# A change to a kernel

A Trainium2 kernel in Tile. Each change is traced through the code before it is run; then its result is given, and at the end why.

## The inputs

From the reference program:

~~~python
D_MODEL = 1024
BATCH = 1
SEQ = 1024
DEPTH = 2
DEC_BATCH = 1
DEC_SEQ = 64
PAST_LEN = 512
CHUNK = 64
EPS = 1e-6
SSD_HEADS = 16
SSD_HEAD_DIM = 64
SSD_INNER = SSD_HEADS * SSD_HEAD_DIM
SSD_GROUPS = 2
SSD_STATE = 128
SSD_CONV = 4
SSD_CONV_DIM = SSD_INNER + 2 * SSD_GROUPS * SSD_STATE
SC_WIDTH = 1024
SC_CONV = 3
AB_PROJ = SSD_INNER + SSD_CONV_DIM + SSD_HEADS + 3 * SC_WIDTH
AB_OUT = SSD_INNER + SC_WIDTH
LRU_WIDTH = 1024
LRU_HEADS = 4
LRU_BW = LRU_WIDTH // LRU_HEADS
LRU_CONV = 4
LRU_C = 8.0
D_FF = 2816
FFN_CONV = 3
kernel_name = "hybrid_ssd_shortconv_rglru_stream_step"
~~~

The reference program's inputs, by name, type and shape:

~~~text
x_prompt: float32 [1, 1024, 1024]
x_sample: float32 [1, 64, 1024]
state_ssd_conv: float32 [1, 3, 1536]
state_ssd: float32 [1, 16, 64, 128]
state_sconv: float32 [1, 2, 1024]
state_lru_conv: float32 [1, 3, 1024]
state_lru: float32 [1, 1024]
state_ffn_conv: float32 [2, 1, 2, 2816]
norm_mix: float32 [2, 1024]
norm_ffn: float32 [2, 1024]
norm_final: float32 [1024]
ab_w_in: float32 [1024, 5648]
ssd_conv_w: float32 [4, 1536]
ssd_conv_b: float32 [1536]
ssd_dt_bias: float32 [16]
ssd_a_log: float32 [16]
ssd_d: float32 [16]
ssd_norm: float32 [1024]
sc_conv_w: float32 [3, 1024]
sc_conv_b: float32 [1024]
ab_w_out: float32 [2048, 1024]
lru_w_in: float32 [1024, 2048]
lru_conv_w: float32 [4, 1024]
lru_conv_b: float32 [1024]
lru_wa: float32 [4, 256, 256]
lru_ba: float32 [4, 256]
lru_wx: float32 [4, 256, 256]
lru_bx: float32 [4, 256]
lru_lambda: float32 [1024]
lru_w_out: float32 [1024, 1024]
ffn_w_in: float32 [2, 1024, 5632]
ffn_conv_w: float32 [2, 3, 2816]
ffn_conv_b: float32 [2, 2816]
ffn_w_out: float32 [2, 2816, 1024]
~~~

## The kernel

This version passes the check below. Parts that the changes do not touch are left out, as marked.

~~~python
import numpy as np
import concourse.bacc as bacc
import concourse.bass as bass
import concourse.tile as tile
from concourse import mybir
from concourse.bass_utils import run_bass_kernel_spmd
F = mybir.dt.float32
R = mybir.dt.float32r
AF = mybir.ActivationFunctionType
OP = mybir.AluOpType
P = 128
D = 1024
KT = D // P
L = 1024
LS = 64
PAD = 4
S0 = L + PAD
T = S0 + LS
NB = 3
BL = T // NB
NCH = L // P
H = 16
FT = 22
EPS = 1e-6
CONVS = {"ssd": (12, 4), "sc": (8, 3), "lru": (8, 4), "ffn0": (FT, 3), "ffn1": (FT, 3)}
def columns():
    at, n = {}, 0
    for k in ("mix0", "mix1", "fn0", "fn1", "fin", "ssdn"):
        at[k] = n
        n += KT
# ... lines 31 to 34 left out
        at[k] = n
        n += c
    return at, n
AT, NPAR = columns()
def b3(t):
    return t[:, 0:T].rearrange("p (b n) -> p b n", b=NB)
def program(nc, tc, a, ctx):
    V, S, G, TE = nc.vector, nc.scalar, nc.gpsimd, nc.tensor
    const = ctx.enter_context(tc.tile_pool(name="const", bufs=1))
    sl = ctx.enter_context(tc.tile_pool(name="sl", bufs=1))
    wp = ctx.enter_context(tc.tile_pool(name="wp", bufs=1))
    sm = ctx.enter_context(tc.tile_pool(name="sm", bufs=1))
    pm = ctx.enter_context(tc.tile_pool(name="pm", bufs=2, space=bass.MemoryType.PSUM))
    pa = ctx.enter_context(tc.tile_pool(name="pa", bufs=2, space=bass.MemoryType.PSUM))
    dram = ctx.enter_context(tc.tile_pool(name="dram", bufs=1, space=bass.MemoryType.DRAM))
    n_of = {}
    def slot(tag, bufs, dt=F, cols=T):
        n_of[tag] = n_of.get(tag, 0) + 1
        return sl.tile([P, cols], dt, tag=tag, bufs=bufs, name=f"{tag}{n_of[tag]}")
    def xg(dt=R, cols=T):
        return slot("xg", 24, dt, cols)
    def xr(dt=F, cols=T):
        return xg(dt, cols)
    def ring(dt=F, cols=T):
        return slot("ring", 8, dt, cols)
    def wk(cols=T):
        return slot("wk", 5, F, cols)
    def conv_buffer():
        return slot("wk", 5, F, T + PAD)
    def small(shape, tag, bufs=1, dt=F):
        n_of[tag] = n_of.get(tag, 0) + 1
        return sm.tile(shape, dt, tag=tag, bufs=bufs, name=f"{tag}{n_of[tag]}")
    def psum():
        n_of["pm"] = n_of.get("pm", 0) + 1
        return pm.tile([P, NB, 512], F, tag="pm", name=f"pm{n_of['pm']}")
    def aux():
        n_of["pa"] = n_of.get("pa", 0) + 1
        return pa.tile([P, 4, P], F, tag="pa", name=f"pa{n_of['pa']}")
    def scratch(name, shape):
        return dram.tile(shape, F, name=name, tag=name)
    par = const.tile([P, NPAR], F, name="par")
    nc.scalar.dma_start(par, a["par"])
    idm = const.tile([P, 2, P], F, name="idm")
    nc.scalar.dma_start(idm, a["idm"])
    ident, tri = idm[:, 0], idm[:, 1]
    ones = const.tile([P, P], F, name="ones")
    G.memset(ones, 1.0)
    eps = const.tile([P, 1], F, name="eps")
    G.memset(eps, EPS)
    def col(key, i=0, n=1, rows=P):
        return par[0:rows, AT[key] + i:AT[key] + i + n]
    half = CONVS["ssd"][0] * (CONVS["ssd"][1] + 1)
    V.tensor_scalar_mul(col("ssd_w", 0, half), col("ssd_w", 0, half), 0.5)
    V.tensor_scalar_mul(col("ba", 0, 16), col("ba", 0, 16), 0.5)
    keep = {k: const.tile([P, n, 2, w - 1], F, name="keep_" + k) for k, (n, w) in CONVS.items()}
    keep_lru = const.tile([P, 8, 2], F, name="keep_lru")
    def weights(src):
        out = []
        n = n_of["w"] = n_of.get("w", 0) + 1
        raws = wp.tile([P, 1024], F, tag="raw", bufs=2, name=f"raw{n}")
        nc.sync.dma_start(raws, src)
        for i in range(2):
            n = n_of["w"] = n_of.get("w", 0) + 1
            raw = raws[:, i * 512:(i + 1) * 512]
            h = wp.tile([P, 512], R, tag="wh", bufs=6, name=f"wh{n}")
            l = wp.tile([P, 512], R, tag="wl", bufs=5, name=f"wl{n}")
            S.activation(h, raw, AF.Copy)
            V.tensor_sub(l, raw, h.bitcast(F))
            out.append((h, l))
        return out
    def piece(w, j):
        at = slice(j % 4 * P, (j % 4 + 1) * P)
        return w[j // 4][0][:, at], w[j // 4][1][:, at]
    between, ticks = [], {"n": 0}
    def step():
        if between:
            try:
                next(between[0])
            except StopIteration:
                between.pop(0)
    def tick():
        ticks["n"] += 1
        if ticks["n"] % 2 == 0 or len(between) > 1:
            step()
    def rest():
        while between:
            step()
    def product(ps, terms):
        n = len(terms) * 3
        i = 0
        for (wh, wl), (xh, xl) in terms:
            for w, x in ((wh, xh), (wl, xh), (wh, xl)):
                for b in range(NB):
                    TE.matmul(ps[:, b, 0:BL], w, x[:, b * BL:(b + 1) * BL], start=i == 0, stop=i == n - 1)
                i += 1
            tick()
    ahead, split_last = {}, {}
    def prefetch(key):
        ahead[key] = weights(a[key[0]][key[1:]])
    def project(key, xs):
        if key not in ahead:
            prefetch(key)
        w = ahead.pop(key)
        ps = psum()
        product(ps, [(piece(w, k), xs[k]) for k in range(KT)])
        return ps[:, :, 0:BL]
    def split(src, make):
        h, l = make(R), make(R)
        S.activation(h, src, AF.Copy)
        V.tensor_sub(l, src, h.bitcast(F))
        return h, l
    def split_scaled(src, scale, make):
        h, l = make(R), make(R)
        S.activation(h, src, AF.Copy, scale=scale)
        split_last[0] = V.scalar_tensor_tensor(l, src, scale, h.bitcast(F), op0=OP.mult, op1=OP.subtract).ins
        return h, l
    def sum_square(ss, src, first, by=V):
        if first:
            S.activation(ss, src, AF.Square)
        else:
            sq = wk()
            S.activation(sq, src, AF.Square)
            by.tensor_add(ss, ss, sq)
    def rms(ss, width):
        v, r, out = wk(), wk(), ss
        for b in range(NB):
            at = slice(b * BL, (b + 1) * BL)
            ps = aux().rearrange("p a b -> p (a b)")[:, 0:BL]
            TE.matmul(ps, ones, ss[:, at], start=True, stop=True)
            rstd(ps, v[:, at], r[:, at], out[:, at], width)
        return out
    def rstd(sums, v, r, out, width):
        S.activation(r, sums, AF.Abs_reciprocal_sqrt, bias=eps, scale=1.0 / width)
        V.tensor_scalar(v, sums, 1.0 / width, EPS, op0=OP.mult, op1=OP.add)
        S.activation(out, r, AF.Square)
        V.scalar_tensor_tensor(out, out, -0.5, v, op0=OP.mult, op1=OP.mult)
        V.scalar_tensor_tensor(out, out, 1.5, r, op0=OP.add, op1=OP.mult)
    def history(cb, kind, i):
        n = CONVS[kind][1] - 1
        G.memset(cb[:, 0:PAD], 0.0)
        G.tensor_copy(cb[:, PAD + S0 - n:PAD + S0], col(kind + "_h", i * n, n))
    def conv(cb, kind, i, out):
        w = CONVS[kind][1]
        history(cb, kind, i)
        G.tensor_copy(keep[kind][:, i, 0], cb[:, PAD + L - w + 1:PAD + L])
        G.tensor_copy(keep[kind][:, i, 1], cb[:, PAD + T - w + 1:PAD + T])
        at = PAD - w + 1
        S.activation(out, cb[:, at:at + T], AF.Identity, bias=col(kind + "_b", i), scale=col(kind + "_w", i * w))
        for k in range(1, w):
            V.scalar_tensor_tensor(out, cb[:, at + k:at + k + T], col(kind + "_w", i * w + k), out, op0=OP.mult, op1=OP.add)
    def softplus(x, tmp1, tmp2):
        S.activation(tmp1, x, AF.Abs)
        V.tensor_scalar_min(tmp1, tmp1, 80.0)
        S.activation(tmp2, tmp1, AF.Exp, scale=-1.0)
# ... lines 189 to 194 left out
        S.activation(ln, tmp1, AF.Ln)
        V.scalar_tensor_tensor(tmp1, tmp1, -1.0, tmp2, op0=OP.add, op1=OP.subtract)
        V.tensor_sub(ln, ln, tmp1)
        V.scalar_tensor_tensor(x, x, 0.0, ln, op0=OP.max, op1=OP.add)
    def chunk(xs, ws, XR, done=None, order=range(KT)):
        for m in order:
            ps = psum()
            product(ps, [(piece(w, m), x) for w, x in zip(ws, xs)])
            V.tensor_add(b3(XR[m]), b3(XR[m]), ps[:, :, 0:BL])
            if done:
                done(m)
    class Next:
        def __init__(self, XR, key, make=None, spill=None):
            self.XR, self.key, self.xs, self.spill = XR, key, [], spill
        order = range(KT)
        def operands(self, m):
            self.xs.append(split_scaled(self.XR[m], col(self.key, m), xg))
        def __call__(self, m):
            self.operands(m)
            if self.spill is not None:
                nc.gpsimd.dma_start(self.spill[m], self.XR[m])
            if m == 0:
                self.ss = slot("ss", 2)
            sum_square(self.ss, self.XR[m], m == 0, G)
        def rs(self):
            return rms(self.ss, D)
    HK = KT // 2
    B = [slice(b * BL, (b + 1) * BL) for b in range(NB)]
    PLACE = {"b11": (0, 0), "b21": (0, 1), "b22": (0, 2), "t1": (1, 0), "t2": (1, 1), "t3": (1, 2), "t4": (2, 0), "k0": (2, 1), "k1": (2, 2)}
    class Pairs(Next):
        order = [m for k in range(HK) for m in (k, k + HK)]
        def operands(self, m):
            if m < HK:
                return
            x0, x1 = self.XR[m - HK], self.XR[m]
            w0, w1 = col(self.key, m - HK), col(self.key, m)
            ts, tu = wk(), wk()
            u, t4 = tu[:, B[0]], tu[:, B[1]]
            h, l = zip(*[(xg(), xg()) for _ in range(3)])
            def scaled(i, b, n, x, w, at):
                to = slice(b * BL, (b + n) * BL)
                S.activation(h[i][:, to], x[:, at], AF.Copy, scale=w)
                V.scalar_tensor_tensor(l[i][:, to], x[:, at], w, h[i][:, to].bitcast(F), op0=OP.mult, op1=OP.subtract)
            S.activation(u, x0[:, B[0]], AF.Copy, scale=w0)
            V.scalar_tensor_tensor(ts[:, B[0]], x0[:, B[1]], w0, u, op0=OP.mult, op1=OP.subtract)
            V.scalar_tensor_tensor(ts[:, B[1]], x1[:, B[1]], w1, ts[:, B[0]], op0=OP.mult, op1=OP.subtract)
            V.scalar_tensor_tensor(t4, x1[:, B[0]], w1, ts[:, B[1]], op0=OP.mult, op1=OP.subtract)
            V.tensor_sub(ts[:, B[2]], ts[:, B[1]], u)
            S.activation(h[2][:, B[0]], t4, AF.Copy)
            V.tensor_sub(l[2][:, B[0]], t4, h[2][:, B[0]].bitcast(F))
            scaled(2, 1, 1, x0, w0, B[2])
            scaled(2, 2, 1, x1, w1, B[2])
            S.activation(h[1], ts, AF.Copy)
            V.tensor_sub(l[1], ts, h[1].bitcast(F))
            scaled(0, 0, 1, x0, w0, B[0])
            scaled(0, 1, 2, x1, w1, slice(0, 2 * BL))
            self.xs.append((h, l))
        def part(self, name, k):
            i, b = PLACE[name]
            h, l = self.xs[k]
            return h[i][:, B[b]], l[i][:, B[b]]
    def seven_weights(key0, key1):
        out = []
        raws = []
        for key in (key0, key1):
            n = n_of["w"] = n_of.get("w", 0) + 1
            raw = wp.tile([P, 1024], F, tag="raw", bufs=2, name=f"raw{n}")
            nc.sync.dma_start(raw, a[key[0]][key[1:]])
            raws.append(raw)
        r0, r1 = raws
        lo, hi = slice(0, 512), slice(512, 1024)
        def ready(raw):
            h, l = ring(R, 1024), ring(R, 1024)
            S.activation(h, raw, AF.Copy)
            V.tensor_sub(l, raw, h.bitcast(F))
            out.append((h, l))
        ready(r1)
        V.tensor_add(r1[:, hi], r1[:, lo], r1[:, hi])
        V.tensor_sub(r1[:, lo], r0[:, lo], r1[:, lo])
        ready(r1)
        ready(r0)
        V.tensor_sub(r0[:, lo], r1[:, hi], r0[:, lo])
        V.tensor_sub(r0[:, hi], r0[:, hi], r0[:, lo])
        ready(r0)
        return out
    def seven(ws, X, put, plain):
        ta, tb = psum(), psum()
        pw, pv1, pv0 = ta[:, 0, 0:BL], ta[:, 1, 0:BL], ta[:, 2, 0:BL]
        px, py, pz = tb[:, 0, 0:BL], tb[:, 1, 0:BL], tb[:, 2, 0:BL]
        def mul(ps, terms, first=True):
            n = len(terms) * HK * 3
            i = 0
            for w, half, name in terms:
                for k in range(HK):
                    at = slice((half * HK + k) * P, (half * HK + k + 1) * P)
                    wh, wl = w[0][:, at], w[1][:, at]
                    xh, xl = X.part(name, k)
                    for wx, x in ((wh, xh), (wl, xh), (wh, xl)):
                        TE.matmul(ps, wx, x, start=first and i == 0, stop=i == n - 1, skip_group_check=True)
                        i += 1
        def held(ps):
            n = n_of["cp"] = n_of.get("cp", 0) + 1
            t = wp.tile([P, BL], F, tag="wh", bufs=6, name=f"cp{n}")
            S.activation(t, ps, AF.Copy)
            return t
        a2, s31, a1, s24 = ws
        mul(pw, [(a2, 1, "t4")])
        mul(pv1, [(a2, 0, "k0"), (a2, 1, "k1")])
        w = held(pw)
        mul(pz, [(s31, 1, "t1")])
        plain(1, pv1)
        mul(px, [(a1, 0, "b11")])
        p5 = held(pz)
        mul(pv0, [(a1, 0, "k0"), (a1, 1, "k1")])
        p1 = held(px)
        mul(py, [(a1, 1, "b21")])
        plain(0, pv0)
        mul(px, [(s24, 0, "t2")], False)
        put(0, 0, py, p1)
        mul(pz, [(s24, 1, "b22")], False)
        u2 = held(px)
        mul(px, [(s31, 0, "t3")], False)
        put(0, 1, pz, u2)
        put(1, 0, px, w)
        put(1, 1, px, p5)
    def chunks(n, produce, w_out, XR, done, after):
        tiles = {}
        def flush(i):
            ws = [weights(w_out[i]), weights(w_out[i + 1])]
            if i + 2 == n and after:
                after()
            use = [tiles.pop(i), tiles.pop(i + 1)]
            if i + 2 == n and not after:
                done(use, ws)
            else:
                chunk(use, ws, XR, *((done, done.order) if i + 2 == n else ()))
        for i in range(n):
            tiles[i] = produce(i)
            if i % 2 == 0 and 2 <= i < n - 2:
                flush(i - 2)
        flush(n - 4)
        flush(n - 2)
    w_in = "ab_in"
    xin, XGs = [], []
    for k in range(KT):
        t = xr()
        nc.sync.dma_start(t, a["x"][:, k])
        xin.append(t)
        XGs.append(split_scaled(t, col("mix0", k), xg))
        if k == 0:
            raw_dt = wp.tile([P, 512], F, tag="raw", bufs=2, name="raw_dt")[:, 0:3 * H * KT].rearrange("p (k n) -> p k n", k=KT)
            w_dt = wp.tile([P, 512], R, tag="wh", bufs=6, name="w_dt")[:, 0:3 * H * KT].rearrange("p (k n) -> p k n", k=KT)
            nc.sync.dma_start(raw_dt, a["w_dt"])
            S.activation(w_dt, raw_dt, AF.Copy)
            V.tensor_sub(w_dt[:, :, 2 * H:], raw_dt[:, :, 2 * H:], w_dt[:, :, 0:H].bitcast(F))
        if k == 2:
            prefetch((w_in, 5))
    ss = slot("ss", 2)
    with tc.issue_after(split_last[0]):
        for k in range(KT):
            sum_square(ss, xin[k], k == 0)
    ps = psum()
# ... lines 357 to 367 left out
    RS = rms(ss, D)
    at_d = scratch("at_d", [H, T])
    al_d = scratch("al_d", [H, NCH + 1])
    t1, t2, t3, At, Mk = ring(), ring(), ring(), ring(), ring()
# ... lines 372 to 387 left out
    V.tensor_tensor_scan(At[r16], Mk[r16], t1[r16], 0.0, op0=OP.mult, op1=OP.add)
# ... lines 389 to 398 left out
    def by_token():
        for _ in range(16):
            yield
        for src, dst in ((At, at_t), (dt16, dt_t)):
# ... lines 403 to 414 left out
        S.activation(cd, cd, AF.Exp)
    def silu_conv(i, ps, make):
        cb = conv_buffer()
        V.tensor_mul(b3(cb[:, PAD:]), ps, b3(RS))
# ... lines 419 to 424 left out
    def group_bc(g):
        bt = silu_conv(8 + g, project((w_in, 2 * g), XGs), xr)
        ct = silu_conv(10 + g, project((w_in, 1 + 2 * g), XGs), xr)
        return bt, ct
# ... lines 429 to 450 left out
    ssz = {}
    def heads(i, xs, zz):
        h0 = 2 * i
        Ra, Rb, Re = ring(), ring(), ring()
# ... lines 455 to 462 left out
        def by_head(t, n, c0, rows=P):
            return t[0:rows, c0:c0 + n, h0:h0 + 2].unsqueeze(3).to_broadcast([rows, n, 2, 64])
        def four(t):
            return t.rearrange("p c (h d) -> p c h d", h=2)
# ... lines 467 to 541 left out
        V.scalar_tensor_tensor(zz, zz, 0.5, xs, op0=OP.mult, op1=OP.mult)
# ... lines 543 to 556 left out
        S.activation(t, zz, AF.Tanh, scale=0.5)
        V.scalar_tensor_tensor(zz, t, 1.0, zz, op0=OP.add, op1=OP.mult)
# ... lines 559 to 561 left out
        ps = project((w_in, 20 + 3 * i), XGs)
# ... lines 563 to 566 left out
        ps = project((w_in, 21 + 3 * i), XGs)
        cb = conv_buffer()
# ... lines 569 to 571 left out
        ps = project((w_in, 22 + 3 * i), XGs)
# ... lines 573 to 580 left out
        xs = silu_conv(i, project((w_in, 4 + 2 * i), XGs), ring)
# ... lines 582 to 586 left out
    RS2 = {}
    def residual(src):
        out = []
        for m in Pairs.order:
            t = ring()
            nc.gpsimd.dma_start(t, src(m))
            out.append((m, t))
        return [t for _, t in sorted(out, key=lambda x: x[0])]
    XR = residual(lambda m: a["x"][:, m])
    def ab_tile(i):
        y = wk()
        if i < 8:
            nc.gpsimd.dma_start(y, ysc_d[i])
        else:
            nc.gpsimd.dma_start(y, yz_d[i - 8])
            V.scalar_tensor_tensor(y, y, col("ssdn", i - 8), RS2[0], op0=OP.mult, op1=OP.mult)
        if i == 6:
            rest()
            RS2[0] = rms(ssz[0], D)
        return split(y, xg)
    def ffn(layer, X, done, after):
        kind = f"ffn{layer}"
        h_d = scratch(f"h_d{layer}", [FT, P, T])
        RS = X.rs()
        two = slice(0, 2 * BL)
        def gate(p):
            cbs = [conv_buffer(), conv_buffer()]
            gs = []
            def put(m, b, ps, t):
                V.tensor_add(cbs[m][:, PAD + b * BL:PAD + (b + 1) * BL], ps, t)
                if b == 1:
                    cb = cbs[m][:, PAD:]
                    V.tensor_mul(cb[:, two], cb[:, two], RS[:, two])
                    g = wk()
                    conv(cbs[m], kind, 2 * p + m, g)
                    S.activation(g, g, AF.Gelu_apprx_tanh)
                    V.tensor_mul(g, g, RS)
                    gs.append(g)
            def plain(m, ps):
                V.tensor_mul(cbs[m][:, PAD + 2 * BL:PAD + T], ps, RS[:, B[2]])
            return put, plain, gs
        def up(p, gs):
            us = [wk(), wk()]
            def put(m, b, ps, t):
                V.tensor_add(us[m][:, B[b]], ps, t)
                if b == 1:
                    V.tensor_mul(us[m][:, two], us[m][:, two], gs[m][:, two])
                    nc.gpsimd.dma_start(h_d[2 * p + m], us[m])
            def plain(m, ps):
                V.tensor_mul(us[m][:, B[2]], ps, gs[m][:, B[2]])
            return put, plain
        groups = [(p, u) for p in range(FT // 2) for u in range(2)]
        def ready(g):
            p, u = g
            return seven_weights(*[("f_in", layer, 2 * (2 * p + m) + u) for m in range(2)])
        ws = X.first
        gs = None
        for n, (p, u) in enumerate(groups):
            nw = ready(groups[n + 1]) if n + 1 < len(groups) else None
            if u == 0:
                put, plain, gs = gate(p)
            else:
                put, plain = up(p, gs)
            seven(ws, X, put, plain)
            ws = nw
        XR = residual(lambda m: X.spill[m])
        done.XR = XR
        def h_tile(f):
            h = wk()
            nc.gpsimd.dma_start(h, h_d[f])
            return split(h, xg)
        chunks(FT, h_tile, a["f_out"][layer], XR, done, after)
        return XR
    def first_weights(X, layer):
        def make():
            X.first = seven_weights(("f_in", layer, 0), ("f_in", layer, 2))
        return make
    nxt = Pairs(XR, "fn0", spill=scratch("xa_d", [KT, P, T]))
    chunks(16, ab_tile, a["ab_out"], XR, nxt, first_weights(nxt, 0))
    x_d = scratch("x_d", [KT, P, T])
    last, nxt = nxt, Next(None, "mix1", spill=x_d)
    ffn(0, last, nxt, lambda: prefetch(("lru_in", 8)))
    XGs = nxt.xs
    sp = small([P, 8], "sp")
    u1, u2, u3 = small([P, 8], "u1"), small([P, 8], "u2"), small([P, 8], "u3")
    with tc.issue_after(split_last[0]):
        V.tensor_scalar_mul(sp, col("lam", 0, 8), -1.0)
    softplus.ln = u3
    softplus(sp, u1, u2)
# ... lines 676 to 679 left out
    state = {}
# ... lines 681 to 689 left out
            V.tensor_mul(b3(cb[:, PAD:]), ps, b3(state["rs"]))
# ... lines 691 to 699 left out
            V.tensor_mul(b3(g), ps, b3(state["rs"]))
# ... lines 701 to 703 left out
    def gates(hd, xb, sx, nx):
        ax = weights(a["lru_ax"][hd])
        def part(o):
            ps = psum()
            product(ps, [(piece(ax, 4 * k + o), sx[k]) for k in range(2)])
            return ps[:, :, 0:BL]
        us = []
# ... lines 711 to 717 left out
        gs = gate_tiles(hd)
# ... lines 719 to 748 left out
    XR = residual(lambda m: x_d[m])
    def c_tile(i):
        g = wk()
        nc.gpsimd.dma_start(g, hs_d[i])
        return split(g, xg)
    nxt = Pairs(XR, "fn1", spill=scratch("xb_d", [KT, P, T]))
    chunks(8, c_tile, a["lru_out"], XR, nxt, first_weights(nxt, 1))
    class Finish:
        XR = None
        def __call__(self, xs, ws):
            finish(xs, ws, self.XR)
    def finish(xs, ws, XR):
        ss = slot("ss", 2)
        RS = slot("ss", 2)
        blocks = [slice(b * BL, (b + 1) * BL) for b in range(NB)]
        sqs, ys = [xg(F) for _ in range(KT)], [xg(F) for _ in range(KT)]
        def accumulate(b, ms):
            at = blocks[b]
            ps = psum()
            for j, m in enumerate(ms):
                i = 0
                for w, (xh, xl) in zip(ws, xs):
                    wh, wl = piece(w, m)
                    for wx, x in ((wh, xh), (wl, xh), (wh, xl)):
                        TE.matmul(ps[:, j, 0:BL], wx, x[:, at], start=i == 0, stop=i == 5)
                        i += 1
            for j, m in enumerate(ms):
                V.tensor_add(XR[m][:, at], XR[m][:, at], ps[:, j, 0:BL])
                S.activation(sqs[m][:, at], XR[m][:, at], AF.Square)
                if b < NB - 1 and m:
                    G.tensor_add(ss[:, at], (ss if m > 1 else sqs[0])[:, at], sqs[m][:, at])
        def chain(b):
            at = blocks[b]
            pt = aux().rearrange("p a b -> p (a b)")[:, 0:BL]
            if b < NB - 1:
                TE.matmul(pt, ones, ss[:, at], start=True, stop=True)
            else:
                for m in range(KT):
                    TE.matmul(pt, ones, sqs[m][:, at], start=m == 0, stop=m == KT - 1)
            v, r = wk(), wk()
            rstd(pt, v[:, at], r[:, at], RS[:, at], D)
        def results(b):
            at = blocks[b]
            on_pool = (1, 4, 7) if b < NB - 1 else ()
            for m in on_pool:
                S.activation(ys[m][:, at], XR[m][:, at], AF.Copy, scale=col("fin", m))
            for m in range(KT):
                y = ys[m][:, at]
                if m in on_pool:
                    G.tensor_mul(y, y, RS[:, at])
                else:
                    V.scalar_tensor_tensor(y, XR[m][:, at], col("fin", m), RS[:, at], op0=OP.mult, op1=OP.mult)
                (nc.gpsimd if m in on_pool else nc.sync).dma_start(a["o_y"][:, m, at], y)
        thirds = (range(0, 3), range(3, 6), range(6, KT))
        for b in range(NB):
            for k, ms in enumerate(thirds):
                accumulate(b, ms)
                if b == 1 and k == 1:
                    chain(0)
        chain(1)
        results(0)
        chain(2)
        results(1)
        results(2)
# ... lines 813 to 816 left out
def tiles_of(w):
    m = w.shape[1] // P
    return np.ascontiguousarray(w.reshape(KT, P, m, P).transpose(2, 1, 0, 3).reshape(m, P, KT * P))
# ... lines 820 to 824 left out
def layout(x):
# ... lines 826 to 830 left out
    par = np.zeros((P, NPAR), np.float32)
    def put(key, v):
        v = np.asarray(v).reshape(v.shape[0], -1)
        par[0:v.shape[0], AT[key]:AT[key] + v.shape[1]] = v
    for key, v in (("mix0", x["norm_mix"][0]), ("mix1", x["norm_mix"][1]), ("fn0", x["norm_ffn"][0]), ("fn1", x["norm_ffn"][1]),
                   ("fin", x["norm_final"]), ("ssdn", x["ssd_norm"])):
        put(key, by_partition(v))
    for key, w, b, st in (("ssd", x["ssd_conv_w"], x["ssd_conv_b"], x["state_ssd_conv"][0]),
                          ("sc", x["sc_conv_w"], x["sc_conv_b"], x["state_sconv"][0]),
                          ("lru", x["lru_conv_w"], x["lru_conv_b"], x["state_lru_conv"][0]),
                          ("ffn0", x["ffn_conv_w"][0], x["ffn_conv_b"][0], x["state_ffn_conv"][0, 0]),
                          ("ffn1", x["ffn_conv_w"][1], x["ffn_conv_b"][1], x["state_ffn_conv"][1, 0])):
# ... lines 843 to 864 left out
    z, xs, bb, cc = tiles_of(w[:, 0:1024]), tiles_of(w[:, 1024:2048]), tiles_of(w[:, 2048:2304]), tiles_of(w[:, 2304:2560])
    gb, gc, sh = tiles_of(w[:, 2576:3600]), tiles_of(w[:, 3600:4624]), tiles_of(w[:, 4624:5648])
    parts.append(np.stack([bb, cc], 1).reshape(4, P, 1024))
    parts.append(np.stack([xs, z], 1).reshape(16, P, 1024))
    parts.append(np.stack([gc, sh, gb], 1).reshape(24, P, 1024))
    out["ab_in"] = np.concatenate(parts)
    wo = x["ab_w_out"].reshape(16, P, D)
    out["ab_out"] = np.concatenate([wo[8:], wo[:8]])
    out["lru_in"] = tiles_of(x["lru_w_in"])
    ax = np.stack([x["lru_wa"], x["lru_wx"]], 2).reshape(4, 2, P, 512)
    out["lru_ax"] = np.ascontiguousarray(ax.transpose(0, 2, 1, 3).reshape(4, P, 1024))
    out["lru_out"] = np.ascontiguousarray(x["lru_w_out"].reshape(8, P, D))
    fi = x["ffn_w_in"]
    out["f_in"] = np.stack([np.stack([tiles_of(fi[l][:, :2816]), tiles_of(fi[l][:, 2816:])], 1).reshape(2 * FT, P, 1024) for l in range(2)])
    out["f_out"] = np.ascontiguousarray(x["ffn_w_out"].reshape(2, FT, P, D))
    return out
OUTS = {"o_y": (P, KT, T), "o_p_ssd": (P, 8, P), "o_s_ssd": (P, 8, P), "o_lru": (P, 16)}
# ... lines 882 to 884 left out
    def states(name):
        s = r["o_" + name].reshape(P, 16, 64)
        return np.ascontiguousarray(s.transpose(1, 2, 0))[None]
# ... lines 888 to 892 left out
    kc, ks, kl, f0, f1 = (kept(k) for k in ("ssd", "sc", "lru", "ffn0", "ffn1"))
# ... lines 894 to 897 left out
def build(nc, arrays):
    from contextlib import ExitStack
    ap = {k: nc.dram_tensor(k, v.shape, F, kind="ExternalInput").ap() for k, v in arrays.items()}
    for k, s in OUTS.items():
        ap[k] = nc.dram_tensor(k, s, F, kind="ExternalOutput").ap()
    with tile.TileContext(nc) as tc, ExitStack() as ctx:
        program(nc, tc, ap, ctx)
# ... lines 905 to 911 left out
~~~

## The check

Each version is built for the chip and then run in the instruction-level simulator with its race detector on. The run must end, and the outputs must be finite and agree with the reference within bounds. A version can fail by a data race, a semaphore race, a deadlock, NaN or inf, wrong values, a read of memory that it has not written, or a refusal by the build. The simulator fills memory that was never written with NaN and refuses most reads of bytes that still belong to an earlier tile. Tile gives a tile its slot at its first write; tiles of one tag take their slots in the order in which the code first writes them, while other ready work may be reordered; a deadlock over slots is found when the kernel is built.

## Change 1, to the kernel above

~~~diff
--- before.py
+++ after.py
@@ -18,6 +18,8 @@
 T = S0 + LS
 NB = 3
 BL = T // NB
+SB = 428
+RB = T - 2 * SB
 NCH = L // P
 H = 16
 FT = 22
@@ -50,11 +52,16 @@
     n_of = {}
     def slot(tag, bufs, dt=F, cols=T):
         n_of[tag] = n_of.get(tag, 0) + 1
-        return sl.tile([P, cols], dt, tag=tag, bufs=bufs, name=f"{tag}{n_of[tag]}")
-    def xg(dt=R, cols=T):
-        return slot("xg", 24, dt, cols)
+        full = 3 * SB if tag == "x2" else cols
+        return sl.tile([P, full], dt, tag=tag, bufs=bufs, name=f"{tag}{n_of[tag]}")[:, 0:cols]
+    def x0(dt=R, cols=T):
+        return slot("x0", 8, dt, cols)
+    def x1(dt=R, cols=T):
+        return slot("x1", 8, dt, cols)
+    def x2(dt=R, cols=T):
+        return slot("x2", 8, dt, cols)
     def xr(dt=F, cols=T):
-        return xg(dt, cols)
+        return x2(dt, cols)
     def ring(dt=F, cols=T):
         return slot("ring", 8, dt, cols)
     def wk(cols=T):
@@ -96,8 +103,8 @@
         for i in range(2):
             n = n_of["w"] = n_of.get("w", 0) + 1
             raw = raws[:, i * 512:(i + 1) * 512]
-            h = wp.tile([P, 512], R, tag="wh", bufs=6, name=f"wh{n}")
-            l = wp.tile([P, 512], R, tag="wl", bufs=5, name=f"wl{n}")
+            h = wp.tile([P, 512], R, tag="wh", bufs=4, name=f"wh{n}")
+            l = wp.tile([P, 512], R, tag="wl", bufs=4, name=f"wl{n}")
             S.activation(h, raw, AF.Copy)
             V.tensor_sub(l, raw, h.bitcast(F))
             out.append((h, l))
@@ -143,24 +150,26 @@
         S.activation(h, src, AF.Copy)
         V.tensor_sub(l, src, h.bitcast(F))
         return h, l
-    def split_scaled(src, scale, make):
-        h, l = make(R), make(R)
+    def split_scaled(src, scale):
+        h, l = x0(R), x1(R)
         S.activation(h, src, AF.Copy, scale=scale)
         split_last[0] = V.scalar_tensor_tensor(l, src, scale, h.bitcast(F), op0=OP.mult, op1=OP.subtract).ins
         return h, l
-    def sum_square(ss, src, first, by=V):
+    def sum_square(ss, src, first):
         if first:
             S.activation(ss, src, AF.Square)
         else:
             sq = wk()
             S.activation(sq, src, AF.Square)
-            by.tensor_add(ss, ss, sq)
-    def rms(ss, width):
-        v, r, out = wk(), wk(), ss
+            V.tensor_add(ss, ss, sq)
+    def rms(ss, width, more=None):
+        v, r, out = wk(), wk(), ss if more is None else more
         for b in range(NB):
             at = slice(b * BL, (b + 1) * BL)
             ps = aux().rearrange("p a b -> p (a b)")[:, 0:BL]
-            TE.matmul(ps, ones, ss[:, at], start=True, stop=True)
+            TE.matmul(ps, ones, ss[:, at], start=True, stop=more is None)
+            if more is not None:
+                TE.matmul(ps, ones, more[:, at], start=False, stop=True)
             rstd(ps, v[:, at], r[:, at], out[:, at], width)
         return out
     def rstd(sums, v, r, out, width):
@@ -196,154 +205,265 @@
         V.scalar_tensor_tensor(tmp1, tmp1, -1.0, tmp2, op0=OP.add, op1=OP.subtract)
         V.tensor_sub(ln, ln, tmp1)
         V.scalar_tensor_tensor(x, x, 0.0, ln, op0=OP.max, op1=OP.add)
-    def chunk(xs, ws, XR, done=None, order=range(KT)):
-        for m in order:
-            ps = psum()
-            product(ps, [(piece(w, m), x) for w, x in zip(ws, xs)])
-            V.tensor_add(b3(XR[m]), b3(XR[m]), ps[:, :, 0:BL])
-            if done:
-                done(m)
     class Next:
-        def __init__(self, XR, key, make=None, spill=None):
+        order = range(KT)
+        ss = None
+        def __init__(self, XR, key, spill=None):
             self.XR, self.key, self.xs, self.spill = XR, key, [], spill
-        order = range(KT)
         def operands(self, m):
-            self.xs.append(split_scaled(self.XR[m], col(self.key, m), xg))
+            self.xs.append(split_scaled(self.XR[m], col(self.key, m)))
         def __call__(self, m):
             self.operands(m)
             if self.spill is not None:
                 nc.gpsimd.dma_start(self.spill[m], self.XR[m])
-            if m == 0:
-                self.ss = slot("ss", 2)
-            sum_square(self.ss, self.XR[m], m == 0, G)
+            if self.ss is None:
+                self.ss, self.n = [slot("ss", 2), slot("ss", 2)], 0
+            if self.n < 2:
+                S.activation(self.ss[self.n], self.XR[m], AF.Square)
+            else:
+                sq = wk()
+                S.activation(sq, self.XR[m], AF.Square)
+                nc.gpsimd.dma_start(self.ss[self.n % 2], sq, accum_op=OP.add)
+            self.n += 1
         def rs(self):
-            return rms(self.ss, D)
+            return rms(self.ss[0], D, self.ss[1])
     HK = KT // 2
-    B = [slice(b * BL, (b + 1) * BL) for b in range(NB)]
-    PLACE = {"b11": (0, 0), "b21": (0, 1), "b22": (0, 2), "t1": (1, 0), "t2": (1, 1), "t3": (1, 2), "t4": (2, 0), "k0": (2, 1), "k1": (2, 2)}
+    B = [slice(0, SB), slice(SB, 2 * SB), slice(2 * SB, T)]
+    PLACE = {"b21": (0, B[0]), "b22": (0, B[1]), "k1": (0, B[2]), "t3": (1, B[0]), "t4": (1, B[1]), "k0": (1, B[2]),
+             "t1": (2, B[0]), "t2": (2, B[1]), "b11": (2, slice(2 * SB, 3 * SB))}
     class Pairs(Next):
         order = [m for k in range(HK) for m in (k, k + HK)]
         def operands(self, m):
             if m < HK:
                 return
-            x0, x1 = self.XR[m - HK], self.XR[m]
+            r0, r1 = self.XR[m - HK], self.XR[m]
             w0, w1 = col(self.key, m - HK), col(self.key, m)
-            ts, tu = wk(), wk()
-            u, t4 = tu[:, B[0]], tu[:, B[1]]
-            h, l = zip(*[(xg(), xg()) for _ in range(3)])
-            def scaled(i, b, n, x, w, at):
-                to = slice(b * BL, (b + n) * BL)
+            both = slice(0, 2 * SB)
+            ta, tb = wk(), wk()
+            t1, t2, t3, t4 = ta[:, B[0]], ta[:, B[1]], tb[:, B[0]], tb[:, B[1]]
+            h, l = zip(*[(x(R), x(R)) for x in (x0, x1, lambda dt: x2(dt, 3 * SB))])
+            def scaled(i, to, x, w, at):
                 S.activation(h[i][:, to], x[:, at], AF.Copy, scale=w)
                 V.scalar_tensor_tensor(l[i][:, to], x[:, at], w, h[i][:, to].bitcast(F), op0=OP.mult, op1=OP.subtract)
-            S.activation(u, x0[:, B[0]], AF.Copy, scale=w0)
-            V.scalar_tensor_tensor(ts[:, B[0]], x0[:, B[1]], w0, u, op0=OP.mult, op1=OP.subtract)
-            V.scalar_tensor_tensor(ts[:, B[1]], x1[:, B[1]], w1, ts[:, B[0]], op0=OP.mult, op1=OP.subtract)
-            V.scalar_tensor_tensor(t4, x1[:, B[0]], w1, ts[:, B[1]], op0=OP.mult, op1=OP.subtract)
-            V.tensor_sub(ts[:, B[2]], ts[:, B[1]], u)
-            S.activation(h[2][:, B[0]], t4, AF.Copy)
-            V.tensor_sub(l[2][:, B[0]], t4, h[2][:, B[0]].bitcast(F))
-            scaled(2, 1, 1, x0, w0, B[2])
-            scaled(2, 2, 1, x1, w1, B[2])
-            S.activation(h[1], ts, AF.Copy)
-            V.tensor_sub(l[1], ts, h[1].bitcast(F))
-            scaled(0, 0, 1, x0, w0, B[0])
-            scaled(0, 1, 2, x1, w1, slice(0, 2 * BL))
+            def plain(i, t):
+                S.activation(h[i][:, both], t[:, both], AF.Copy)
+                V.tensor_sub(l[i][:, both], t[:, both], h[i][:, both].bitcast(F))
+            scaled(0, slice(0, T), r1, w1, slice(0, T))
+            S.activation(t4, r0[:, B[0]], AF.Copy, scale=w0)
+            V.scalar_tensor_tensor(t1, r0[:, B[1]], w0, t4, op0=OP.mult, op1=OP.subtract)
+            V.scalar_tensor_tensor(t2, r1[:, B[1]], w1, t1, op0=OP.mult, op1=OP.subtract)
+            V.tensor_sub(t3, t2, t4)
+            V.scalar_tensor_tensor(t4, r1[:, B[0]], w1, t2, op0=OP.mult, op1=OP.subtract)
+            scaled(1, B[2], r0, w0, B[2])
+            scaled(2, slice(2 * SB, 3 * SB), r0, w0, B[0])
+            plain(2, ta)
+            plain(1, tb)
             self.xs.append((h, l))
+            if len(self.xs) > 2:
+                self.first.step()
         def part(self, name, k):
-            i, b = PLACE[name]
+            i, at = PLACE[name]
             h, l = self.xs[k]
-            return h[i][:, B[b]], l[i][:, B[b]]
-    def seven_weights(key0, key1):
-        out = []
-        raws = []
-        for key in (key0, key1):
-            n = n_of["w"] = n_of.get("w", 0) + 1
-            raw = wp.tile([P, 1024], F, tag="raw", bufs=2, name=f"raw{n}")
-            nc.sync.dma_start(raw, a[key[0]][key[1:]])
-            raws.append(raw)
-        r0, r1 = raws
-        lo, hi = slice(0, 512), slice(512, 1024)
-        def ready(raw):
-            h, l = ring(R, 1024), ring(R, 1024)
-            S.activation(h, raw, AF.Copy)
-            V.tensor_sub(l, raw, h.bitcast(F))
-            out.append((h, l))
-        ready(r1)
-        V.tensor_add(r1[:, hi], r1[:, lo], r1[:, hi])
-        V.tensor_sub(r1[:, lo], r0[:, lo], r1[:, lo])
-        ready(r1)
-        ready(r0)
-        V.tensor_sub(r0[:, lo], r1[:, hi], r0[:, lo])
-        V.tensor_sub(r0[:, hi], r0[:, hi], r0[:, lo])
-        ready(r0)
-        return out
-    def seven(ws, X, put, plain):
+            return h[i][:, at], l[i][:, at]
+    class Ready:
+        def __init__(self, key0, key1, swap=False):
+            self.w, self.swap = {}, swap
+            self.raws = []
+            for key in (key0, key1):
+                n = n_of["w"] = n_of.get("w", 0) + 1
+                raw = wp.tile([P, 1024], F, tag="raw", bufs=2, name=f"raw{n}")
+                nc.sync.dma_start(raw, a[key[0]][key[1:]])
+                self.raws.append(raw)
+            self.steps = self.make()
+        def step(self):
+            next(self.steps, None)
+        def make(self):
+            r0, r1 = self.raws
+            lo, hi = slice(0, 512), slice(512, 1024)
+            def place(name):
+                self.w[name] = ring(R, 1024), ring(R, 1024)
+            def ready(name, raw):
+                h, l = self.w[name]
+                S.activation(h, raw, AF.Copy)
+                V.tensor_sub(l, raw, h.bitcast(F))
+            place("a2")
+            ready("a2", r1)
+            V.tensor_add(r1[:, hi], r1[:, lo], r1[:, hi])
+            V.tensor_sub(r1[:, lo], r0[:, lo], r1[:, lo])
+            yield
+            place("a1")
+            ready("a1", r0)
+            V.tensor_sub(r0[:, lo], r1[:, hi], r0[:, lo])
+            V.tensor_sub(r0[:, hi], r0[:, hi], r0[:, lo])
+            yield
+            place("s24")
+            place("s31")
+            last = [("s24", r0), ("s31", r1)]
+            if self.swap:
+                last.reverse()
+            ready(*last[0])
+            yield
+            ready(*last[1])
+            yield
+    def seven(ws, X, put, plain, end, nxt, mode="mid", rs=None):
         ta, tb = psum(), psum()
-        pw, pv1, pv0 = ta[:, 0, 0:BL], ta[:, 1, 0:BL], ta[:, 2, 0:BL]
-        px, py, pz = tb[:, 0, 0:BL], tb[:, 1, 0:BL], tb[:, 2, 0:BL]
-        def mul(ps, terms, first=True):
-            n = len(terms) * HK * 3
-            i = 0
-            for w, half, name in terms:
-                for k in range(HK):
-                    at = slice((half * HK + k) * P, (half * HK + k + 1) * P)
-                    wh, wl = w[0][:, at], w[1][:, at]
-                    xh, xl = X.part(name, k)
-                    for wx, x in ((wh, xh), (wl, xh), (wh, xl)):
-                        TE.matmul(ps, wx, x, start=first and i == 0, stop=i == n - 1, skip_group_check=True)
-                        i += 1
+        pw, v1, v0 = ta[:, 0, 0:SB], ta[:, 1, 0:RB], ta[:, 2, 0:RB]
+        px, py, pz = tb[:, 0, 0:SB], tb[:, 1, 0:SB], tb[:, 2, 0:SB]
+        def mul(ps, w, half, name, start=True, ks=range(HK)):
+            for k in ks:
+                at = slice((half * HK + k) * P, (half * HK + k + 1) * P)
+                wh, wl = ws.w[w][0][:, at], ws.w[w][1][:, at]
+                xh, xl = X.part(name, k)
+                for i, (wx, x) in enumerate(((wh, xh), (wl, xh), (wh, xl))):
+                    TE.matmul(ps, wx, x, start=start and k == 0 and i == 0, stop=k == HK - 1 and i == 2, skip_group_check=True)
         def held(ps):
             n = n_of["cp"] = n_of.get("cp", 0) + 1
-            t = wp.tile([P, BL], F, tag="wh", bufs=6, name=f"cp{n}")
+            t = wp.tile([P, 512], F, tag="wh", bufs=4, name=f"cp{n}")[:, 0:SB]
             S.activation(t, ps, AF.Copy)
             return t
-        a2, s31, a1, s24 = ws
-        mul(pw, [(a2, 1, "t4")])
-        mul(pv1, [(a2, 0, "k0"), (a2, 1, "k1")])
-        w = held(pw)
-        mul(pz, [(s31, 1, "t1")])
-        plain(1, pv1)
-        mul(px, [(a1, 0, "b11")])
-        p5 = held(pz)
-        mul(pv0, [(a1, 0, "k0"), (a1, 1, "k1")])
-        p1 = held(px)
-        mul(py, [(a1, 1, "b21")])
-        plain(0, pv0)
-        mul(px, [(s24, 0, "t2")], False)
-        put(0, 0, py, p1)
-        mul(pz, [(s24, 1, "b22")], False)
-        u2 = held(px)
-        mul(px, [(s31, 0, "t3")], False)
+        def V1():
+            mul(v1, "a2", 0, "k0")
+            mul(v1, "a2", 1, "k1", False)
+        def V0():
+            mul(v0, "a1", 0, "k0")
+            mul(v0, "a1", 1, "k1", False)
+        def W():
+            mul(pw, "a2", 1, "t4")
+        def Z1():
+            mul(pz, "s31", 1, "t1")
+        def Z2():
+            mul(pz, "s24", 1, "b22", False)
+        def X1():
+            mul(px, "a1", 0, "b11")
+        def X2():
+            mul(px, "s24", 0, "t2", False)
+        def X3():
+            mul(px, "s31", 0, "t3", False)
+        def Y():
+            mul(py, "a1", 1, "b21")
+        step = nxt.step if nxt is not None else lambda: None
+        if mode == "mid":
+            W()
+            V1()
+            w = held(pw)
+            Z1()
+            plain(1, v1)
+            step()
+            X1()
+            p5 = held(pz)
+            V0()
+            p1 = held(px)
+            X2()
+            Y()
+            plain(0, v0)
+            u2 = held(px)
+            step()
+            put(0, 0, py, p1)
+            Z2()
+        elif mode == "first":
+            ws.step()
+            Y()
+            mul(v1, "a2", 1, "k1")
+            mul(v0, "a1", 1, "k1")
+            ws.step()
+            for k in range(HK):
+                mul(px, "a1", 0, "b11", True, [k])
+                mul(pz, "s31", 1, "t1", True, [k])
+                mul(pw, "a2", 1, "t4", True, [k])
+                mul(v1, "a2", 0, "k0", False, [k])
+                mul(v0, "a1", 0, "k0", False, [k])
+            p1 = held(px)
+            p5 = held(pz)
+            w = held(pw)
+            rs()
+            plain(1, v1)
+            step()
+            X2()
+            plain(0, v0)
+            u2 = held(px)
+            put(0, 0, py, p1)
+            step()
+            Z2()
+        else:
+            Z1()
+            X1()
+            p5 = held(pz)
+            W()
+            p1 = held(px)
+            X2()
+            w = held(pw)
+            V1()
+            u2 = held(px)
+            V0()
+            plain(1, v1)
+            Y()
+            plain(0, v0)
+            put(0, 0, py, p1)
+            Z2()
+        step()
+        X3()
         put(0, 1, pz, u2)
         put(1, 0, px, w)
         put(1, 1, px, p5)
-    def chunks(n, produce, w_out, XR, done, after):
-        tiles = {}
-        def flush(i):
-            ws = [weights(w_out[i]), weights(w_out[i + 1])]
-            if i + 2 == n and after:
-                after()
-            use = [tiles.pop(i), tiles.pop(i + 1)]
-            if i + 2 == n and not after:
-                done(use, ws)
-            else:
-                chunk(use, ws, XR, *((done, done.order) if i + 2 == n else ()))
-        for i in range(n):
-            tiles[i] = produce(i)
-            if i % 2 == 0 and 2 <= i < n - 2:
-                flush(i - 2)
-        flush(n - 4)
-        flush(n - 2)
+        step()
+        end(0)
+        end(1)
+    def out_weights(w_out, i, n, half):
+        out = []
+        for q in range(0, n, 2):
+            raw = wp.tile([P, 1024], F, tag="raw", bufs=2, name=f"rawo{n_of.setdefault('w', 0)}")
+            n_of["w"] += 1
+            for j in range(2):
+                nc.sync.dma_start(raw[:, j * 512:(j + 1) * 512], w_out[i + q + j, :, half * 512:(half + 1) * 512])
+            for j in range(2):
+                k = n_of["w"] = n_of["w"] + 1
+                h = wp.tile([P, 512], R, tag="wh", bufs=4, name=f"wh{k}")
+                l = wp.tile([P, 512], R, tag="wl", bufs=4, name=f"wl{k}")
+                S.activation(h, raw[:, j * 512:(j + 1) * 512], AF.Copy)
+                V.tensor_sub(l, raw[:, j * 512:(j + 1) * 512], h.bitcast(F))
+                out.append((h, l))
+        return out
+    def chunks(sizes, produce, w_out, XR, done, after, order=range(KT)):
+        n, tiles = sum(sizes), []
+        order = list(order)
+        def until(i):
+            while len(tiles) < min(i, n):
+                tiles.append(produce(len(tiles)))
+        i = 0
+        for size in sizes:
+            last = i + size == n
+            until(i + size + 1)
+            if last and isinstance(done, Finish):
+                ws = [out_weights(w_out, i, size, half) for half in range(2)]
+                done(tiles[i:], list(zip(*ws)))
+                return
+            ws = out_weights(w_out, i, size, 0)
+            for p, m in enumerate(order):
+                if p == KT // 2:
+                    ws = out_weights(w_out, i, size, 1)
+                    if last:
+                        after()
+                ps = psum()
+                at = slice(p % 4 * P, (p % 4 + 1) * P)
+                product(ps, [((h[:, at], l[:, at]), x) for (h, l), x in zip(ws, tiles[i:i + size])])
+                V.tensor_add(b3(XR[m]), b3(XR[m]), ps[:, :, 0:BL])
+                if last:
+                    done(m)
+            i += size
+    class Finish:
+        XR = None
+        def __call__(self, xs, ws):
+            finish(xs, ws, self.XR)
     w_in = "ab_in"
     xin, XGs = [], []
     for k in range(KT):
         t = xr()
         nc.sync.dma_start(t, a["x"][:, k])
         xin.append(t)
-        XGs.append(split_scaled(t, col("mix0", k), xg))
+        XGs.append(split_scaled(t, col("mix0", k)))
         if k == 0:
             raw_dt = wp.tile([P, 512], F, tag="raw", bufs=2, name="raw_dt")[:, 0:3 * H * KT].rearrange("p (k n) -> p k n", k=KT)
-            w_dt = wp.tile([P, 512], R, tag="wh", bufs=6, name="w_dt")[:, 0:3 * H * KT].rearrange("p (k n) -> p k n", k=KT)
+            w_dt = wp.tile([P, 512], R, tag="wh", bufs=4, name="w_dt")[:, 0:3 * H * KT].rearrange("p (k n) -> p k n", k=KT)
             nc.sync.dma_start(raw_dt, a["w_dt"])
             S.activation(w_dt, raw_dt, AF.Copy)
             V.tensor_sub(w_dt[:, :, 2 * H:], raw_dt[:, :, 2 * H:], w_dt[:, :, 0:H].bitcast(F))
@@ -603,68 +723,71 @@
         if i == 6:
             rest()
             RS2[0] = rms(ssz[0], D)
-        return split(y, xg)
+        return split(y, x1 if i < 14 else x2)
     def ffn(layer, X, done, after):
         kind = f"ffn{layer}"
         h_d = scratch(f"h_d{layer}", [FT, P, T])
-        RS = X.rs()
-        two = slice(0, 2 * BL)
+        two = slice(0, 2 * SB)
+        state = {}
+        def rs():
+            state["rs"] = X.rs()
         def gate(p):
             cbs = [conv_buffer(), conv_buffer()]
             gs = []
             def put(m, b, ps, t):
-                V.tensor_add(cbs[m][:, PAD + b * BL:PAD + (b + 1) * BL], ps, t)
-                if b == 1:
-                    cb = cbs[m][:, PAD:]
-                    V.tensor_mul(cb[:, two], cb[:, two], RS[:, two])
-                    g = wk()
-                    conv(cbs[m], kind, 2 * p + m, g)
-                    S.activation(g, g, AF.Gelu_apprx_tanh)
-                    V.tensor_mul(g, g, RS)
-                    gs.append(g)
+                V.tensor_add(cbs[m][:, PAD + b * SB:PAD + (b + 1) * SB], ps, t)
+            def end(m):
+                RS = state["rs"]
+                cb = cbs[m][:, PAD:]
+                V.tensor_mul(cb[:, two], cb[:, two], RS[:, two])
+                g = wk()
+                conv(cbs[m], kind, 2 * p + m, g)
+                S.activation(g, g, AF.Gelu_apprx_tanh)
+                V.tensor_mul(g, g, RS)
+                gs.append(g)
             def plain(m, ps):
-                V.tensor_mul(cbs[m][:, PAD + 2 * BL:PAD + T], ps, RS[:, B[2]])
-            return put, plain, gs
+                V.tensor_mul(cbs[m][:, PAD + 2 * SB:PAD + T], ps, state["rs"][:, B[2]])
+            return (put, plain, end), gs
         def up(p, gs):
             us = [wk(), wk()]
             def put(m, b, ps, t):
                 V.tensor_add(us[m][:, B[b]], ps, t)
-                if b == 1:
-                    V.tensor_mul(us[m][:, two], us[m][:, two], gs[m][:, two])
-                    nc.gpsimd.dma_start(h_d[2 * p + m], us[m])
+            def end(m):
+                V.tensor_mul(us[m][:, two], us[m][:, two], gs[m][:, two])
+                nc.gpsimd.dma_start(h_d[2 * p + m], us[m])
             def plain(m, ps):
                 V.tensor_mul(us[m][:, B[2]], ps, gs[m][:, B[2]])
-            return put, plain
+            return put, plain, end
         groups = [(p, u) for p in range(FT // 2) for u in range(2)]
         def ready(g):
             p, u = g
-            return seven_weights(*[("f_in", layer, 2 * (2 * p + m) + u) for m in range(2)])
+            return Ready(*[("f_in", layer, 2 * (2 * p + m) + u) for m in range(2)])
         ws = X.first
         gs = None
         for n, (p, u) in enumerate(groups):
             nw = ready(groups[n + 1]) if n + 1 < len(groups) else None
             if u == 0:
-                put, plain, gs = gate(p)
+                todo, gs = gate(p)
             else:
-                put, plain = up(p, gs)
-            seven(ws, X, put, plain)
+                todo = up(p, gs)
+            seven(ws, X, *todo, nw, "first" if n == 0 else "last" if nw is None else "mid", rs)
             ws = nw
         XR = residual(lambda m: X.spill[m])
         done.XR = XR
         def h_tile(f):
-            h = wk()
+            h = slot("ss", 2) if f == 1 else wk()
             nc.gpsimd.dma_start(h, h_d[f])
-            return split(h, xg)
-        chunks(FT, h_tile, a["f_out"][layer], XR, done, after)
+            return split(h, x2)
+        chunks([2] * (FT // 2), h_tile, a["f_out"][layer], XR, done, after)
         return XR
     def first_weights(X, layer):
         def make():
-            X.first = seven_weights(("f_in", layer, 0), ("f_in", layer, 2))
+            X.first = Ready(("f_in", layer, 0), ("f_in", layer, 2), True)
         return make
-    nxt = Pairs(XR, "fn0", spill=scratch("xa_d", [KT, P, T]))
-    chunks(16, ab_tile, a["ab_out"], XR, nxt, first_weights(nxt, 0))
+    nxt = Pairs(XR, "fn0", scratch("xa_d", [KT, P, T]))
+    chunks([2] * 6 + [4], ab_tile, a["ab_out"], XR, nxt, first_weights(nxt, 0), Pairs.order)
     x_d = scratch("x_d", [KT, P, T])
-    last, nxt = nxt, Next(None, "mix1", spill=x_d)
+    last, nxt = nxt, Next(None, "mix1", x_d)
     ffn(0, last, nxt, lambda: prefetch(("lru_in", 8)))
     XGs = nxt.xs
     sp = small([P, 8], "sp")
@@ -750,18 +873,14 @@
     def c_tile(i):
         g = wk()
         nc.gpsimd.dma_start(g, hs_d[i])
-        return split(g, xg)
-    nxt = Pairs(XR, "fn1", spill=scratch("xb_d", [KT, P, T]))
-    chunks(8, c_tile, a["lru_out"], XR, nxt, first_weights(nxt, 1))
-    class Finish:
-        XR = None
-        def __call__(self, xs, ws):
-            finish(xs, ws, self.XR)
+        return split(g, x1 if i < 6 else x2)
+    nxt = Pairs(XR, "fn1", scratch("xb_d", [KT, P, T]))
+    chunks([2, 2, 4], c_tile, a["lru_out"], XR, nxt, first_weights(nxt, 1), Pairs.order)
     def finish(xs, ws, XR):
         ss = slot("ss", 2)
         RS = slot("ss", 2)
         blocks = [slice(b * BL, (b + 1) * BL) for b in range(NB)]
-        sqs, ys = [xg(F) for _ in range(KT)], [xg(F) for _ in range(KT)]
+        sqs, ys = [x0(F) for _ in range(KT)], [x1(F) for _ in range(KT)]
         def accumulate(b, ms):
             at = blocks[b]
             ps = psum()
@@ -869,11 +988,14 @@
     parts.append(np.stack([gc, sh, gb], 1).reshape(24, P, 1024))
     out["ab_in"] = np.concatenate(parts)
     wo = x["ab_w_out"].reshape(16, P, D)
-    out["ab_out"] = np.concatenate([wo[8:], wo[:8]])
+    pairs = [m for k in range(KT // 2) for m in (k, k + KT // 2)]
+    def paired(w):
+        return np.ascontiguousarray(w.reshape(w.shape[0], P, KT, P)[:, :, pairs].reshape(w.shape))
+    out["ab_out"] = paired(np.concatenate([wo[8:], wo[:8]]))
     out["lru_in"] = tiles_of(x["lru_w_in"])
     ax = np.stack([x["lru_wa"], x["lru_wx"]], 2).reshape(4, 2, P, 512)
     out["lru_ax"] = np.ascontiguousarray(ax.transpose(0, 2, 1, 3).reshape(4, P, 1024))
-    out["lru_out"] = np.ascontiguousarray(x["lru_w_out"].reshape(8, P, D))
+    out["lru_out"] = paired(x["lru_w_out"].reshape(8, P, D))
     fi = x["ffn_w_in"]
     out["f_in"] = np.stack([np.stack([tiles_of(fi[l][:, :2816]), tiles_of(fi[l][:, 2816:])], 1).reshape(2 * FT, P, 1024) for l in range(2)])
     out["f_out"] = np.ascontiguousarray(x["ffn_w_out"].reshape(2, FT, P, D))
~~~

### Trace

1. Hunks in order.
   - SB=428 and RB=1092-856=236.
   - `slot` returns a sliced view. Tag `xg` (24) becomes `x0`, `x1` and `x2` (8 each), with `x2` 1284 wide.
   - `wh` goes 6→4 and `wl` 5→4.
   - `split_scaled` takes x0/x1. `sum_square` loses `by`. `rms` gains `more`.
   - `Next` keeps two `ss` tiles and adds squares by an accumulating DMA.
   - `Pairs` and `PLACE` are re-laid.
   - `seven_weights` becomes the generator `Ready`. `seven` gets three modes.
   - `out_weights` and `chunks` load half rows.
   - `ffn` gets `end` callbacks, and `h_tile` f==1 uses `ss`.
   - `ab_tile`, `c_tile` and `finish` get new tags. `ab_out` and `lru_out` columns are permuted on the host.

2. Space in bytes per partition. Old `xg`: 24·4368=104832. New: 8·4368·2+8·5136=69888+41088=110976, so +6144. `wh` loses two and `wl` one, 3·2048=6144. The net is 0, and `held` asking for [P,512] keeps the `wh` size. PSUM is still 2·3+2·1=8 banks, and 428 and 236 columns fit a 512-word bank. Closed.

3. Names. `xg` is gone; every printed use is replaced. `Pairs.operands` renames its locals to r0, r1, so `x0`, `x1` in the zip are the outer functions. The left-out parts could call `sum_square` with a fourth argument; this cannot be seen. `Finish` is defined before the first `chunks`, and `finish` is defined before the final ffn's callback can run.

4. Values in `Pairs`. t4 first holds w0·r0[B0]. Then t1=w0·r0[B1]-that, t2=w1·r1[B1]-t1, t3=t2-that, t4=w1·r1[B0]-t2. These are the old five quantities. t3 reads t4 before the overwrite. Tile 0 is w1·r1 whole, giving b21, b22 and k1. Tile 1 holds tb (t3, t4) and k0 at B[2]. Tile 2 holds ta (t1, t2) and b11 at 856..1284, inside 1284. `plain` copies only 0..856, which ta and tb have written. Every part read is written.

5. `Ready` arithmetic. a2=r1. r1hi=lo+hi and r1lo=r0lo-r1lo. a1=r0 before its change. r0lo=r1hi-r0lo and r0hi-=r0lo. s31 comes from r1 and s24 from r0, as before. With `swap` the order of the last two is reversed, but each name keeps its raw.

6. Does `self.first` exist when stepped? Order is 0,4,1,5,2,6,3,7. `after()` runs at p=4. len(xs) is 3 at p=5 (step: a2) and 4 at p=7 (step: a1). "first" mode then steps s31 before Y, and s24 before the k loop. Y needs a1 (made), Z1's terms need s31 (made), X2 needs s24 (made). Closed.

7. Ring slots. XR holds all eight. a2 at p=5 waits for XR0 and XR4, whose readers end at p=1; a1 waits for XR1 and XR5; the last four need XR2,6,3,7. In "mid" the next a2 follows W and V1, the last readers of a2. The next a1 follows X1, V0 and Y. The next s24 follows X2 and Z2, and s31 follows X3. "first" meets the same conditions.

8. Raw slots. In group 0, `ready(groups[1])` writes two raws in code before `ws.step()` reads the old two. Is that a cycle? The blocked DMAs are on the sync queue. The old raws' remaining readers are ACT and Vector instructions that need ring slots from XR, fed by gpsimd DMAs and Vector. None needs the new raws, so other work proceeds and the release comes.

9. x1 and x2 in the last ab chunk. Tiles 12 and 13 hold four x1, tiles 14 and 15 four x2. Pairs at p=1 and p=3 take the other four of each. At p=5 the writes of `h[1]` wait for the products of p=7. Those products need a PSUM tile freed by `V.tensor_add` for XR[6], and weights already loaded at p=4; none needs p=5's operands. Work blocked: ta, tb (p=5), then ta', tb' (p=7) plus one transient sq, five wk slots of five. Squares leave through DMA into `ss`, so they release. No cycle. The lru chunk (tiles 4,5 in x1; 6,7 in x2) has the same counts.

10. Hidden xr users: the old pool left 24-16=8 beside XGs; x2 gives 8. h tiles: three or four live pairs of x2, eight slots. Closed.

11. wh/wl at 4. `held` makes four: w, p5, p1, u2, all live together at most. The last 4-wide chunk holds four, and half 1 waits for p=3. `finish` takes two halves of two. Three full weight sets already exceeded the old `wl` 5, so two sets (four) suffice for `wl`. `w_dt` adds one `wh`; its product lies in left-out lines.

12. PSUM groups. Banks: pw, v1, v0, px, py, pz are six separate banks. The Trainium skill's PSUM page says a first flag clears only its own bank, so the interleaved k loop is safe. v1 in "first" starts with k1 and then adds k0 with False. px accumulates b11, t2, t3, with `held` between; pz t1 then b22. These match the old sums. `start and k == 0 and i == 0` starts once per bank.

13. Accumulating DMA. `nc.gpsimd.dma_start(self.ss[self.n % 2], sq, accum_op=OP.add)` is from gpsimd, fp32 to fp32 SBUF. The skill's DMA page allows accumulate only there and warns that another access to the same bytes must wait on the semaphore. n=0,1 write by Square first. n=2 and n=4 hit ss[0] as two writes of one tile, a write-after-write that the tracked tile history orders with a wait; the `rms` matmul is a tracked read. 1092 elements is below 2048. `rms` writes `more[:, at]` after the matmul of that block has read it.

14. ss slots (2). RS ends its reads before the ab tiles, and RS2 with ab_tile(15), before done. After `rms`, ss[0] frees and `h_tile(1)` takes it or the other; it ends at its split. The next pair and `finish` then fit.

15. wk in ffn. cb1, cb0, g0, g1, then us1, us0: at most four or five, each released by earlier code's readers. `end(m)` follows all puts. `history` overwrites 1025..1027 after `plain` wrote B[2]. Columns 0..856 and 856..1092 cover T.

16. Output weights. Position p in the permuted ab_out and lru_out is m=order[p]: 0,4,1,5 | 2,6,3,7, and the slice is p%4 of the half. f_out is unpermuted with range order. `list(zip(*ws))` gives per tile (half 0, half 1), which `piece` expects.

17. Weighing. The riskiest new accesses are the accumulate DMA, closed by the tracked write-after-write on `ss`, and the early raws of step 8, closed by readers independent of the sync queue. No printed line leads to a fault, so the forecast is a pass, with residual risk in slot deadlock and left-out lines.

Verdict before the run: it passes the check (chance of passing: 80 in 100).

### Result

The version passed the check. It also gave the right result on a Trainium2 chip.

## Why change 1 passed

A near version deadlocked:

~~~text
DeadlockException: Deadlock detected!
Tile rawo176_6910 (needed by I-6911, InstDMACopy from kernel.py::417) is waiting for a slot of tag 'raw' of pool 'wp' (bufs=2); all of that tag's slots are held by raw175_6688, raw176_6690.
Tile ring77_7150 (needed by I-7152, InstActivation from kernel.py::287) is waiting for a slot of tag 'ring' of pool 'sl' (bufs=8); all of that tag's slots are held by ring67_5414, ring68_5416, ring69_5418, ring70_5420, ring71_6900, ring72_6901, ring73_7035, ring74_7036.
If the tiles on a line above must be live at the same time, raise bufs= for their tag or give some of them another tag.
  line 1030, in kernel: build(nc, arrays)
[cut]
~~~

From that version to this one:

~~~diff
--- before.py
+++ after.py
@@ -260,5 +260,5 @@
             plain(1, tb)
             self.xs.append((h, l))
-            if len(self.xs) > 1:
+            if len(self.xs) > 2:
                 self.first.step()
         def part(self, name, k):
@@ -439,9 +439,9 @@
                 return
             ws = out_weights(w_out, i, size, 0)
-            if last:
-                after()
             for p, m in enumerate(order):
                 if p == KT // 2:
                     ws = out_weights(w_out, i, size, 1)
+                    if last:
+                        after()
                 ps = psum()
                 at = slice(p % 4 * P, (p % 4 + 1) * P)
~~~

The easiest place to break is the last chunk before a feed-forward layer, where output weights and the first `Ready` share tag `raw` with two slots. Here `ws = out_weights(w_out, i, size, 1)` stands before `after()`, so the half-1 output weights claim `raw` first. Their readers need no ring slot, so they release it, and `Ready` then takes the two slots.

In the near version `after()` ran before the loop. The message shows `raw175` and `raw176` holding both slots while `rawo176`, a tile of `out_weights`, waits. `Ready` keeps its raws until its last two splits are made. `ring77` waits, and by the numbering it is likely the first half of "s31", which `swap` makes first. The eight ring holders are likely the a2 pair (`ring71`, `ring72`), the a1 pair (`ring73`, `ring74`) and XR 2, 6, 3 and 7 (`ring67` to `ring70`). Those four finish only with products of half 1, whose weights wait for `raw`. That closes the cycle.

The rule comes from the statement of the check and the message: slots go out at first write, in code order within a tag. The other hunk, `len(self.xs) > 2`, moves the first `self.first.step()` to the third pair, after the moved `after()`. With the old condition, p=3 would use `self.first` before it exists (not run).

The trace in hindsight. The outcome was right, but the central risk was only brushed. Step 6 placed `after()` at p=4, and step 9 relied on "weights already loaded at p=4". Step 8 tested `raw` only between `Ready` groups, and no step tested `Ready` against `out_weights`, the pair in the near version's message.

Step 15 is false in "`history` overwrites 1025..1027": for ffn, n=2, so it writes buffer columns 1030 and 1031, data positions 1026 and 1027.

Steps 3, 10 and 11 rested partly on left-out lines. The pass settles for the simulator their open points: `sum_square` callers, hidden `xr` users and `w_dt`. It also settles the slot doubts of steps 8, 9 and 14. The chip gave the right result too.

To carry over. When a prefetch moves into a chunk whose own later loads use the same pool tag, check that those loads are first written before the prefetch. Do so where the prefetched tiles are released only after slots that the chunk's remaining work must free.
